# A change to a kernel

A Trainium2 kernel in raw Bass. Each change is traced through the code before it is run; then its result is given, and at the end why.

## The inputs

From the reference program:

~~~python
D_MODEL = 1024
BATCH = 1
SEQ = 128
DEPTH = 2
DEC_BATCH = 1
DEC_SEQ = 256
PAST_LEN = 128
GRID_W = 64
N_EVEN = (DEPTH + 1) // 2
N_ODD = DEPTH // 2
D_A = D_MODEL // 2
D_B = D_MODEL - D_A
A_HEADS = 4
A_DK = D_A // A_HEADS
A_DV = D_A // A_HEADS
B_HEADS = 8
B_DH = D_B // B_HEADS
NA_ROWS = 8
NA_COLS = 16
CHUNK = 32
Q_BLOCK = 128
CONV_W = 3
D_FF = ((8 * D_MODEL // 3 + 127) // 128) * 128
N_MOD = 9
AB_IN = 5 * D_A + 3 * D_B
EPS = 1e-6
LB_MAX = 1.0 - 1e-4
kernel_name = "hybrid_hgrn2_natten_shortconv_diffusion_step"
_drawn_inputs = setup_inputs
def setup_inputs(seed: int = 0) -> dict:
    key = jax.random.key(seed)
    ks = jax.random.split(key, 24)
    D = D_MODEL
    def nrm(k, shape, s):
        return jax.random.normal(k, shape, jnp.float32) * s
    return {
        'x_prompt': nrm(ks[0], (BATCH, SEQ, D), 1.0),
        'x_sample': nrm(ks[1], (DEC_BATCH, DEC_SEQ, D), 1.0),
        'c': nrm(ks[2], (DEC_BATCH, D), 1.0),
        'state_hgrn': nrm(ks[3], (DEC_BATCH, N_EVEN, 2, A_HEADS, A_DK, A_DV), 0.5),
        'cache_k': nrm(ks[4], (DEC_BATCH, N_EVEN, B_HEADS, PAST_LEN, B_DH), 1.0),
        'cache_v': nrm(ks[5], (DEC_BATCH, N_EVEN, B_HEADS, PAST_LEN, B_DH), 1.0),
        'c_ctx': nrm(ks[6], (D,), 1.0),
        'mod_w': nrm(ks[7], (DEPTH, D, N_MOD * D), D ** -0.5),
        'mod_b': nrm(ks[8], (DEPTH, N_MOD * D), 0.02),
        'norm_pre': 1.0 + nrm(ks[9], (DEPTH, 3, D), 0.02),
        'norm_post': 1.0 + nrm(ks[10], (DEPTH, 3, D), 0.02),
        'ffn_w_in': nrm(ks[11], (DEPTH, 2, D, 2 * D_FF), D ** -0.5),
        'ffn_w_out': nrm(ks[12], (DEPTH, 2, D_FF, D), D_FF ** -0.5),
        'ab_w_in': nrm(ks[13], (N_EVEN, D, AB_IN), D ** -0.5),
        'ab_w_out': nrm(ks[14], (N_EVEN, D_A + D_B, D), (D_A + D_B) ** -0.5),
        'a_lb': nrm(ks[15], (N_EVEN, 2, D_A), 1.0),
        'a_gnorm': 1.0 + nrm(ks[16], (N_EVEN, A_DV), 0.02),
        'b_rpb': nrm(ks[17], (N_EVEN, B_HEADS, 2 * NA_ROWS - 1, 2 * NA_COLS - 1), 0.1),
        'cv_w_in': nrm(ks[18], (N_ODD, D, 3 * D), D ** -0.5),
        'cv_conv': nrm(ks[19], (N_ODD, CONV_W, D), CONV_W ** -0.5),
        'cv_w_out': nrm(ks[20], (N_ODD, D, D), D ** -0.5),
    }
def setup_inputs(seed=0):
    import zlib
    import numpy as np
    out = dict(_drawn_inputs(seed))
    spreads = {}
    factors = {'norm_post': 2.95, 'a_gnorm': 4.979, 'b_rpb': 5.025}
    for name, (base, spread) in spreads.items():
        noise = np.random.default_rng([zlib.crc32(name.encode()), seed]).standard_normal(out[name].shape)
        drawn = base * np.exp(spread * noise) if base else spread * noise
        out[name] = __import__('jax').numpy.asarray(drawn.astype(out[name].dtype))
    for name, factor in factors.items():
        out[name] = (out[name] * factor).astype(out[name].dtype)
    return out
~~~

## The kernel

This version passes the check below. Parts that the changes do not touch are left out, as marked.

~~~python
from contextlib import ExitStack
import numpy as np
import concourse.bass as bass
from concourse import mybir
P = 128
D_MODEL, SEQ, DEC_SEQ, DEPTH = 1024, 128, 256, 2
NT = SEQ + DEC_SEQ
GROUPS = ((0, SEQ), (SEQ, NT))
KD = D_MODEL // P
D_FF = 2816
KF = D_FF // P
D_A = D_MODEL // 2
HEADS_A, HEADS_B, DH = 4, 8, 64
AB_IN = 8 * D_A
GRID_W, NA_COLS, NA_ROWS, ROWS = 64, 16, 8, DEC_SEQ // 64
RPB_W, RPB_H = 2 * NA_COLS - 1, 2 * NA_ROWS - 1
TOKS = NT // P
# ... lines 18 to 22 left out
RING = 6
# ... lines 24 to 30 left out
PAR_MOD, PAR_PRE, PAR_POST, PAR_CONV, PAR_LB, PAR_GN, PAR_COND = 0, 144, 192, 240, 264, 272, 273
# ... lines 32 to 37 stand in the diff
    masks = np.zeros((P, 2 * LEVELS, P // 2), np.int32)
    for lv in range(LEVELS):
        b = 1 << lv
# ... lines 41 to 50 left out
    return np.eye(P, dtype=np.float32), masks, window[order], flip
def plan():
    stages, slot, split, mod = {}, 0, 0, 0
    kinds = []
    def add(name, n, kind):
        nonlocal slot, split, mod
        stages[name] = dict(a=slot, m=split, q=mod, n=n)
        slot += n
        for _ in range(n):
            if kind == "split":
                split += 1
# ... lines 62 to 75 stand in the diff
          identity, level_masks, window_mask, flip_scaled,
          y_prompt, y_sample, state_new, cache_k_new, cache_v_new, upto=6):
    stages, kinds = plan()
    ctx = ExitStack()
    with ctx:
        def sb(name, shape, dt=F32):
            return ctx.enter_context(nc.sbuf_tensor(name, shape, dt))
        def sem(name):
            return ctx.enter_context(nc.semaphore(name))
        X = sb("X", [P, KD, NT])
        RAW = sb("RAW", [P, RING, 8, 256])
        WH = sb("WH", [P, 4, 8, P], F32R)
        WL = sb("WL", [P, 4, 8, P], F32R)
        TT = sb("TT", [P, 4, NT])
        SQ = sb("SQ", [P, 2, NT])
        ACC = sb("ACC", [P, NT])
        ROOT = sb("ROOT", [P, NT])
        RSTD = sb("RSTD", [P, NT])
        IDENT = sb("IDENT", [P, P])
        ONES = sb("ONES", [P, P])
        LMASK = sb("LMASK", [P, 2 * LEVELS, P // 2], I32)
# ... lines 97 to 103 stand in the diff
        LBT = sb("LBT", [P, 4, 8])
        SMALL = sb("SMALL", [P, 3, 4])
        EPSC = sb("EPSC", [P, 1])
        with nc.sbuf_tensor("OUTF", [P, KD, NT], F32) as OUTF:
            pass
        HH = sb("HH", [P, KD, NT], F32R)
        HL = sb("HL", [P, KD, NT], F32R)
# ... lines 111 to 124 left out
        BQ, BK, BV = mix(0, 4, NT), mix(W15, 4, NT), mix(2 * W15, TOKS, 512)
        BIAS = mix(3 * W15, 6, GRID_W)
        CKT, CV = mix(3 * W15 + 384, 4, P), mix(3 * W15 + 896, HEADS_B, DH)
        AT0 = 3 * W15 + 1408
        QF, KFW, FF, FB, KBW, V, G = (mix(AT0 + i * W15, 4, NT) for i in range(7))
        VT = mix(AT0 + 5 * W15, TOKS, 512)
        CKR = TT[:, :, :].rearrange("p a b -> p (a b)")[:, 0:512]
        QB = BK
        ATT = mix(2 * W15, UNITS, P)
        ST = mix(3 * W15 + 384, 8, P)
        OUTM = mix(AT0 + 2 * W15, KD, NT)
        KS = TT[:, :, :].rearrange("p a b -> p (a b)").rearrange("p (u t) -> p u t", u=UNITS)
        KTOK = TT[:, :, :].rearrange("p a b -> p (a b)")[:, 0:1024].rearrange("p (h j t) -> p h j t", h=2, j=4)
        KOUT = SQ[:, :, :].rearrange("p a b -> p (a b)")[:, 0:512]
        CB, CG = mix(0, KD, PADDED), mix(KD * PADDED, KD, PADDED)
# ... lines 140 to 143 left out
        PS = TT[:, 0:1, :].rearrange("p a (t n) -> p (a t) n", t=3)
        bank = [ctx.enter_context(nc.psum_tensor(f"bank{i}", [P, 512], F32)) for i in range(8)]
        raw_landed = [sem(f"raw_landed{i}") for i in range(RING)]
        setup_landed = sem("setup_landed")
        x_landed = sem("x_landed")
        half_hi = sem("half_hi")
# ... lines 150 to 155 stand in the diff
        par_ready = sem("par_ready")
        cond_ready = sem("cond_ready")
        lb_step = sem("lb_step")
        const_set = sem("const_set")
# ... lines 160 to 173 left out
        out_done = sem("out_done")
        sq_added = sem("sq_added")
        delta = sem("delta")
        proj_out = sem("proj_out")
# ... lines 178 to 193 left out
        def ring_at(st, j):
            return (stages[st]["a"] + j) % RING, (stages[st]["a"] + j) // RING
        def src_of(st, n):
# ... lines 197 to 204 stand in the diff
            if kind == "ffn":
                if st.startswith("in"):
                    return cols(ffn_w_in[f // 2, f % 2], (n // 2) * 256 + (n % 2) * D_FF), 8
                q, r = divmod(n, 3)
# ... lines 209 to 214 left out
        AB_ORDER = [10, 11, 12, 13, 14, 15, 0, 1, 6, 7, 2, 3, 4, 5, 8, 9]
        def used(st, n, b):
            return 4 + 2 * (stages[st]["m"] + n) + b + 1
        def split_act(e, st, jj, nk, i=0):
# ... lines 219 to 222 left out
                def half(b=b):
                    if b == 0:
                        e.wait_ge(raw_landed[p], (i + uses + 1) * 16)
                    e.wait_ge(half_used, i * 12 + (2 * m + b + 1))
                    e.activation(WH[:, (2 * m + b) % 4, 0:nk, :], RAW[:, p, 0:nk, b * P:(b + 1) * P],
                                 ACT.Copy).then_inc(half_hi, 1)
                yield_b.append(half)
            return yield_b
        def split_dve(e, st, jj, nk, i=0):
# ... lines 232 to 235 left out
                def half(b=b):
                    k = (2 * m + b) % 4
                    e.wait_ge(half_hi, i * 12 + (2 * m + b + 1))
                    e.tensor_tensor(WL[:, k, 0:nk, :], RAW[:, p, 0:nk, b * P:(b + 1) * P],
                                    WH[:, k, 0:nk, :].bitcast(F32), ALU.subtract).then_inc(half_ready, 1)
                out.append(half)
            return out
        def out_nk(st, n):
            kind = SUBLAYERS[int(st[-1])][0]
            return min(8, KF - 8 * (n % 3)) if kind == "ffn" and st.startswith("out") else 8
        def ahead(e, split, s, part, n):
            st, n2 = f"{part}{s}", n + 2
            if n2 >= stages[st]["n"]:
                if part == "out":
                    return [lambda: None] * 2
                st, n2 = f"out{s}", n2 - stages[st]["n"]
            return split(e, st, n2, out_nk(st, n2))
        def ffn_pairs(e, body):
# ... lines 254 to 258 left out
        def pe_half(e, st, jj, xh, xl, nk, out, first, last, i=0, h_wait=None):
            H = 2 * stages[st]["m"] + jj
# ... lines 261 to 269 left out
        def cols3(t):
            return t[:, 0:NT]
# ... lines 272 to 282 left out
        def _(sp):
# ... lines 284 to 308 left out
            def load(st, jj, src, nk, i=0):
                p, _ = ring_at(st, jj)
                return sp.dma_start(RAW[:, p, 0:nk, :], src).then_inc(raw_landed[p], 16)
            def wait_ring(g):
                if g >= RING:
                    kind, m, q = kinds[g - RING]
                    if kind == "split":
                        sp.wait_ge(half_ready, 2 * m)
# ... lines 317 to 323 stand in the diff
                        wait_ring(d["a"] + n)
                        load(st, n, *src_of(st, n))
                    w = ffn_w_in[SUBLAYERS[int(st[-1])][1] // 2, SUBLAYERS[int(st[-1])][1] % 2]
# ... lines 327 to 338 left out
                        load(st, n, *src_of(st, n))
# ... lines 340 to 345 stand in the diff
            pool.wait_ge(setup_landed, 16 * 14)
# ... lines 347 to 362 left out
            for lv in range(LEVELS):
                b = 1 << lv
                for w in range(2):
# ... lines 366 to 368 left out
                    else:
                        pool.wait_ge(lvl_t, 2 * (lv - 1) + w + 1)
                    k = halves((KFW, KBW)[w], b)[:, :, w, :]
                    pool.tensor_tensor(k, k, total((FF, FB)[w], b, 1 - w), ALU.mult).then_inc(lvl_k, 1)
# ... lines 373 to 383 stand in the diff
                               scale=1.0 / n_in).then_inc(root_done, 1)
            def pre(s):
                for pp in range(4):
                    act.wait_ge(x_ready, 4 * s + pp + 1)
                    if pp >= 2:
# ... lines 389 to 396 stand in the diff
                        a = act.activation(HH[:, d, t0:t1], TT[:, d % 2, t0:t1], ACT.Identity,
                                           bias=MOD[:, 24 * s + d, g:g + 1], scale=CA[:, s, d, g:g + 1])
                    a.then_inc(h_hi, 1)
                for n in range(2):
                    for half in split_act(act, f"in{s}", n, 8):
                        half()
            def out_tile(s, OUT, st, n, b, d):
                act.wait_ge(half_used, used(st, n, b))
                if d >= 2:
# ... lines 406 to 412 stand in the diff
                a.then_inc(out_done, 1)
            def post(s):
                root(bank[0], D_MODEL, (stat_done, 5 * s + 5))
            def ffn(s):
                f, st = SUBLAYERS[s][1], f"in{s}"
                def pair(i, j):
# ... lines 419 to 421 left out
                    for b in range(2):
# ... lines 423 to 425 left out
                        act.activation(TT[:, b, :], cols3(bank[b]), ACT.Silu).then_inc(silu_done, 1)
                    nxt[1][0]()
                    nxt[1][1]()
                    for b in range(2):
                        act.wait_ge(gated, i * 6 + (2 + base + b + 1))
# ... lines 431 to 459 stand in the diff
                act.activation(CKT.rearrange("p a b -> p (a b)"), bank[6][:], ACT.Copy).then_inc(ctx_ready, 1)
                act.wait_ge(proj_out, 12)
                act.dma_start(cache_v_new[0, 0].rearrange("h t d -> t h d"),
                              BV[:, 0, :].rearrange("p (h d) -> p h d", h=HEADS_B)).then_inc(kv_stored, 16)
                for step in range(24 + 3):
# ... lines 465 to 474 left out
                    if 0 <= u < 24:
# ... lines 476 to 479 left out
                        act.activation(SQ[:, u % 2, 0:n], bank[6][:, 0:n], ACT.Copy).then_inc(p_copied, 1)
                    u = step - 3
                    if 0 <= u < 24 and u % 6 == 5:
                        act.wait_ge(pv_done, u + 1)
# ... lines 484 to 489 stand in the diff
                act.dma_start(cache_k_new[0, 0].rearrange("h t d -> t h d"),
                              KOUT.rearrange("p (h d) -> p h d", h=HEADS_B)).then_inc(kv_stored, 16)
                act.wait_ge(proj_out, 32)
                for w, (z, k) in enumerate(((FF, KFW), (FB, KBW))):
                    act.activation(k, z, ACT.Sigmoid, scale=-1.0).then_inc(sig_done, 1)
# ... lines 495 to 508 stand in the diff
                    if h == 0:
# ... lines 510 to 516 left out
                    act.activation(SQ[:, h % 2, :], cols3(bank[OB[h]]), ACT.Square).then_inc(o_sq, 1)
                    act.activation(FF[:, h, :], cols3(bank[OB[h]]), ACT.Copy).then_inc(o_copied, 1)
# ... lines 519 to 525 stand in the diff
                act.wait_ge(state_stored, 32)
                for n in range(4):
                    for half in ahead(act, split_act, s, "out", n):
                        half()
                    for b in range(2):
                        out_tile(s, OUTM, f"out{s}", n, b, 2 * n + b)
            def odd(s):
                for tau in range(24):
                    if tau % 2 == 0:
                        for half in ahead(act, split_act, s, "in", tau // 2):
                            half()
                    d = tau % 8
                    if tau < 16:
                        act.wait_ge(half_used, used(f"in{s}", tau // 2, tau % 2))
                        dst = (CB if tau < 8 else CG)[:, d, :]
# ... lines 541 to 550 left out
                for n in range(4):
                    for half in ahead(act, split_act, s, "out", n):
# ... lines 553 to 558 stand in the diff
                post(s)
                if s < upto - 1:
# ... lines 561 to 567 left out
        def _(dve):
# ... lines 569 to 584 left out
            dve.tensor_scalar(LBT[:, 3, :], LBT[:, 2, :], -1.0, 1.0, ALU.mult, ALU.add).then_inc(lb_step, 1)
            for d in range(KD):
                dve.wait_ge(tp_done, 2 + d)
                x = dve.tensor_copy(X[:, d, :], cols3(bank[1 + d % 4]))
                if d % 2:
# ... lines 590 to 620 stand in the diff
                        dve.wait_ge(h_full, 8 * s + d - 1)
                    dve.tensor_tensor(TT[:, d % 2, :], X[:, d, :], RSTD[:], ALU.mult).then_inc(h_scaled, 1)
# ... lines 623 to 659 left out
            def ffn(s):
                f, st = SUBLAYERS[s][1], f"in{s}"
                def pair(i, j):
# ... lines 663 to 667 left out
                    for b in range(2):
# ... lines 669 to 672 left out
                        dve.tensor_tensor(TT[:, 2 + b, :], TT[:, b, :], cols3(bank[2 + b]),
                                          ALU.mult).then_inc(gated, 1)
                    for b in range(2):
                        dve.wait_ge(act_hi, i * 6 + (base + b + 1))
                        at = bass.ds(i * 6 + (j + b), 1)
                        dve.tensor_tensor(AL[:, at, :], TT[:, 2 + b:3 + b, :], AH[:, at, :].bitcast(F32),
# ... lines 679 to 685 stand in the diff
                    if n % 3 == 2:
                        for b in range(2):
# ... lines 688 to 696 stand in the diff
                    u = step
# ... lines 698 to 747 left out
                for lv in range(LEVELS):
                    b = 1 << lv
                    for w in range(2):
# ... lines 751 to 765 left out
                        else:
                            dve.wait_ge(lvl_t, 2 * (lv - 1) + w + 1)
                        qh = halves(q, b)[:, :, 1 - w, :]
                        dve.tensor_tensor(qh, qh, total(f, b, w), ALU.mult).then_inc(lvl_q, 1)
                        dve.wait_ge(lvl_k, 2 * lv + w + 1)
# ... lines 771 to 776 stand in the diff
                    dve.wait_ge(st_mm, h + 1)
                    B = bank[3 + h % 2]
# ... lines 779 to 785 left out
                for h in range(HEADS_A):
# ... lines 787 to 789 left out
                    dve.tensor_tensor(FF[:, h, :], FF[:, h, :], RSTD[:], ALU.mult).then_inc(o_step, 1)
                    dve.wait_ge(o_step, 4 * h + 2)
                    dve.scalar_tensor_tensor(FF[:, h, :], FF[:, h, :], PAR[:, PAR_GN:PAR_GN + 1], G[:, h, :],
                                             ALU.mult, ALU.mult).then_inc(o_step, 1)
                    dve.wait_ge(cat_hi, 4 + h + 1)
                    dve.tensor_tensor(HL[:, h, :], FF[:, h, :], HH[:, h, :].bitcast(F32),
                                      ALU.subtract).then_inc(o_step, 1)
                for n_ in range(4):
                    for half in ahead(dve, split_dve, s, "out", n_):
                        half()
                    for b in range(2):
                        add_square(s, 2 * n_ + b)
            def odd(s):
                for t in (CB, CG, U):
                    for at in (0, SEQ + 1, PADDED - 1):
                        x = dve.memset(t[:, :, at:at + 1], 0.0)
# ... lines 806 to 841 left out
                for n in range(4):
                    for half in ahead(dve, split_dve, s, "out", n):
                        half()
# ... lines 845 to 850 stand in the diff
                {"ffn": ffn, "even": even, "odd": odd}[kind](s)
# ... lines 852 to 858 stand in the diff
                    dve.tensor_copy(XS[:, t, b * 512:(b + 1) * 512], bank[(2 * t + b) % 4 + 4][:]) \
                        .then_inc(y_copied, 1)
        @block.tensor
        def _(pe):
            pe.sem_inc(half_used, 4)
            pe.wait_ge(setup_landed, 16 * 14)
            for t in range(3):
                n = min(P, PAR_ROWS - t * P)
                mm = pe.transpose(bank[0][:, t * P:t * P + n], PS[0:n, t, :], IDENT[0:n, 0:n])
            mm.then_inc(tp_done, 1)
            pe.wait_ge(x_landed, 48)
            for d in range(KD):
                if d >= 4:
                    pe.wait_ge(delta, (d - 4) // 2 + 1) if d % 2 == 0 else pe.wait_ge(x_ready, (d - 4) // 2 + 1)
# ... lines 873 to 889 stand in the diff
                    pe.wait_ge(xsq_done, 4 * s + pp + 1)
                    for b in range(2):
                        src = SQ[:, b, :] if pp % 2 == 0 else TT[:, 2 + b, :]
                        mm = pe.matmul(cols3(bank[1]), ONES[:], src, start=(pp + b == 0), stop=(pp == 3 and b == 1))
# ... lines 894 to 897 left out
            def ffn(s):
                f, st = SUBLAYERS[s][1], f"in{s}"
                def pair(i, j):
                    base = 22 * f + j
# ... lines 902 to 905 left out
                    for b in range(2):
                        pe.wait_ge(gated, i * 6 + (base + b + 1))
# ... lines 908 to 915 stand in the diff
                        r = j % 3
                        for b in range(2):
# ... lines 918 to 922 left out
                            pe_half(pe, st, 2 * j + b, lambda kk: AH[:, 8 * r + kk, :],
                                    lambda kk: AL[:, 8 * r + kk, :], out_nk(st, j), cols3(bank[4 + t]),
                                    r == 0, r == 2, i)
# ... lines 926 to 931 stand in the diff
                        pe.wait_ge(out_done, 8 * s + d + 1)
                        pe_half(pe, f"out{s}", d, hh, hl, 8, cols3(bank[4 + d % 4]), True, True)
            def even(s):
                def proj(tau):
                    if tau >= 4:
                        pe.wait_ge(proj_out, tau - 3)
                    part = AB_ORDER[tau // 2] // 2
                    if part not in (3, 7):
# ... lines 940 to 956 stand in the diff
                for ht in range(4):
                    mm = pe.transpose(bank[6][:, ht * P:(ht + 1) * P], CKR[:, ht * P:(ht + 1) * P], IDENT[:])
# ... lines 959 to 965 stand in the diff
                        h, i = divmod(u, 3)
                        ht, pb = h // 2, DH * (h % 2)
                        S = bank[4 + u % 2]
# ... lines 969 to 991 left out
                    if 0 <= u < 24:
# ... lines 993 to 1000 left out
                        for t, v in enumerate(vals):
                            mm = pe.matmul(out, v, SQ[:, u % 2, t * P:(t + 1) * P], start=(t == 0),
                                           stop=(t == len(vals) - 1))
# ... lines 1004 to 1014 stand in the diff
                                   start=True, stop=True)
                    if u % 4 == 3:
                        mm.then_inc(diag_mm, 1)
                for lv in range(LEVELS):
                    b = 1 << lv
                    for w in range(2):
# ... lines 1021 to 1023 left out
                        else:
                            pe.wait_ge(lvl_q, 2 * (lv - 1) + w + 1)
                            pe.wait_ge(lvl_k, 2 * (lv - 1) + w + 1)
                            pe.wait_ge(lvl_out, 4 * (lv - 1) + 2 * w + 2)
                        for u in range(UNITS):
                            rhs = unit(q, u).rearrange("p (m w i) -> p m w i", w=2, i=b)[:, :, 1 - w, :]
                            out = bank[3 + 2 * w + u // 6][:, (u % 6) * 64:(u % 6 + 1) * 64]
# ... lines 1031 to 1036 stand in the diff
                    if h < HEADS_A:
# ... lines 1038 to 1044 stand in the diff
                        pe.wait_ge(k_copied, g + 1)
                        if g >= 2:
                            pe.wait_ge(st_ready, 4 * (g - 1))
                        for j, blk in enumerate((0, 1, 0, 2)):
                            mm = pe.matmul(bank[3 + g % 2][:, j * P:(j + 1) * P], KTOK[:, g % 2, j, :],
                                           VT[:, blk, g * P:(g + 1) * P], start=True, stop=True)
                        mm.then_inc(st_mm, 1)
                for h in range(HEADS_A):
                    pe.wait_ge(st_ready, 4 * h + 4)
                    O = bank[OB[h]]
                    for t in range(TOKS):
                        out = O[:, t * P:(t + 1) * P]
                        terms = [(VT[:, t, h * P:(h + 1) * P], ATT[:, TOKS * h + t, :])]
                        if t > 0:
                            first = (ST[:, h, :], KFW[:, h, P:2 * P])
                            last = (ST[:, 4 + h, :], KBW[:, h, P:2 * P])
                            terms.append((first[t - 1], QF[:, h, t * P:(t + 1) * P]))
                            terms.append((last[2 - t], QB[:, h, t * P:(t + 1) * P]))
# ... lines 1063 to 1073 stand in the diff
                out_small(s)
            def odd(s):
# ... lines 1076 to 1082 left out
                pe.wait_ge(cat_ready, 4 + KD)
                out_small(s)
            pe.sem_inc(silu_done, 2)
# ... lines 1086 to 1101 stand in the diff
                    if 2 * t + b >= 4:
                        pe.wait_ge(y_copied, 2 * t + b - 3)
                    for d in range(4):
                        mm = pe.transpose(bank[(2 * t + b) % 4 + 4][:, d * P:(d + 1) * P],
# ... lines 1106 to 1121 left out
    for i, shape in enumerate(_OUTS):
# ... lines 1123 to 1126 left out
~~~

## The check

Each version is built for the chip and then run in the instruction-level simulator with its race detector on. The run must end, and the outputs must be finite and agree with the reference within bounds. A version can fail by a data race, a semaphore race, a deadlock, NaN or inf, wrong values, a read of memory that it has not written, or a refusal by the build. The simulator fills memory that was never written with NaN and refuses most reads of bytes that still belong to an earlier tile.

## Change 1, to the kernel above

~~~diff
--- before.py
+++ after.py
@@ -32,6 +32,13 @@
 PAR_ROWS = 289
 SUBLAYERS = (("ffn", 0), ("even", 0), ("ffn", 1), ("ffn", 2), ("odd", 0), ("ffn", 3))
 HALF = (0.5, 1.0, 0.5, 0.5, 1.0, 0.5)
+BUBBLE = ("modB", "modD", "modE", "modF", "modG")
+MOD_GROUPS = {"mod0": 2, "modA": 2, "modB": 1, "modC": 9, "modD": 1, "modE": 1, "modF": 1, "modG": 1}
+def first_group(st):
+    names = list(MOD_GROUPS)
+    return sum(MOD_GROUPS[n] for n in names[:names.index(st)])
+MOD_BANK = [7 - g % 2 for g in range(18)]
+MOD_BANK[5:8] = [2, 3, 2]
 def constants():
     s = np.arange(P)[:, None]
     c = np.arange(P // 2)[None, :]
@@ -62,14 +69,14 @@
             else:
                 mod += 1
             kinds.append((kind, split, mod))
-    add("mod0", 8, "mod")
+    add("mod0", 4 * MOD_GROUPS["mod0"], "mod")
     for s, (kind, _) in enumerate(SUBLAYERS):
         add(f"in{s}", {"ffn": 22, "even": 16, "odd": 12}[kind], "split")
-        if s == 0:
-            add("mod1", 12, "mod")
+        if s < 2:
+            add(("modA", "modC")[s], 4 * MOD_GROUPS[("modA", "modC")[s]], "mod")
         add(f"out{s}", {"ffn": 12, "even": 4, "odd": 4}[kind], "split")
         if s < 5:
-            add(f"mod{s + 2}", 12 if s < 4 else 4, "mod")
+            add(BUBBLE[s], 4 * MOD_GROUPS[BUBBLE[s]], "mod")
     return stages, kinds
 def trunk(nc, x_prompt, x_sample, c, state_hgrn, cache_k, cache_v, c_ctx, mod_w, mod_b, norm_pre, norm_post,
           ffn_w_in, ffn_w_out, ab_w_in, ab_w_out, a_lb, a_gnorm, b_rpb, cv_w_in, cv_conv, cv_w_out,
@@ -97,7 +104,8 @@
         WINDOW = sb("WINDOW", [P, GRID_W])
         FLIP = sb("FLIP", [P, P])
         PAR = sb("PAR", [P, NT])
-        COND = sb("COND", [P, KD, 2])
+        COND = sb("COND", [P, KD, 32])
+        ROWS = sb("ROWS", [P, 256])
         MOD = sb("MOD", [P, 144, 2])
         CA = sb("CA", [P, 6, KD, 2])
         CC = sb("CC", [P, 6, KD, 2])
@@ -150,6 +158,9 @@
         half_ready = sem("half_ready")
         half_used = sem("half_used")
         mod_used = sem("mod_used")
+        mod_rows = sem("mod_rows")
+        mod_turned = sem("mod_turned")
+        mod_cols = sem("mod_cols")
         coef_ready = sem("coef_ready")
         coef_step = sem("coef_step")
         tp_done = sem("tp_done")
@@ -197,8 +208,7 @@
             def cols(w, col, k0=0, k1=8):
                 return w.rearrange("(k p) n -> p k n", p=P)[:, k0:k1, bass.ds(col, 256)]
             if st.startswith("mod"):
-                b = int(st[3:])
-                t = (0 if b == 0 else 24 * b - 8) + 2 * n
+                t = 8 * first_group(st) + 2 * n
                 return cols(mod_w[t // 72], (t % 72) * P), 8
             s = int(st[-1])
             kind, f = SUBLAYERS[s]
@@ -317,7 +327,7 @@
                     else:
                         sp.wait_ge(mod_used, q)
             for st, d in stages.items():
-                if int(st[-1]) >= (max(upto, 1) + 1 if st.startswith("mod") else upto):
+                if not st.startswith("mod") and int(st[-1]) >= upto or st == BUBBLE[min(upto, 5) - 1] and upto < 6:
                     break
                 if st.startswith("in") and SUBLAYERS[int(st[-1])][0] == "ffn":
                     for n in range(RING):
@@ -340,6 +350,7 @@
         @block.gpsimd
         def _(pool):
             pool.memset(ONES[:], 1.0)
+            pool.memset(COND[:], 0.0)
             pool.memset(EPSC[:], EPS).then_inc(const_set, 1)
             if upto < 2:
                 return
@@ -373,11 +384,23 @@
         @block.scalar
         def _(act):
             act.wait_ge(par_ready, 1)
-            act.activation(COND[:], PAR[:, PAR_COND:PAR_COND + 16].rearrange("p (g k) -> p k g", g=2),
+            act.wait_ge(const_set, 1)
+            act.activation(COND[:, :, 0:2], PAR[:, PAR_COND:PAR_COND + 16].rearrange("p (g k) -> p k g", g=2),
                            ACT.Silu).then_inc(cond_ready, 1)
             act.wait_ge(lb_step, 1)
             act.activation(LBT[:, 0, :], LBT[:, 1, :], ACT.Exp).then_inc(lb_step, 1)
-            act.wait_ge(const_set, 1)
+            def mod_rows_out(g):
+                B = bank[MOD_BANK[g]]
+                act.wait_ge(mod_used, 4 * g + 4)
+                if g >= 1:
+                    act.wait_ge(mod_turned, g)
+                act.activation(ROWS[:], B[:, 0:256], ACT.Copy).then_inc(mod_rows, 1)
+            def mod_cols_out(g):
+                B = bank[MOD_BANK[g]]
+                act.wait_ge(mod_turned, g + 1)
+                act.activation(MOD[:, 8 * g:8 * g + 8, :].rearrange("p (q h) g -> p h q g", h=2),
+                               B[:, 0:16].rearrange("p (h q g) -> p h q g", h=2, q=4),
+                               ACT.Copy).then_inc(mod_cols, 1)
             def root(src, n_in, when):
                 act.wait_ge(*when)
                 act.activation(ROOT[:], cols3(src), ACT.Sqrt, bias=EPSC[:, 0:1],
@@ -389,8 +412,12 @@
                         act.wait_ge(stat_done, 5 * s + pp - 1)
                     act.activation(SQ[:] if pp % 2 == 0 else TT[:, 2:4, :], X[:, 2 * pp:2 * pp + 2, :],
                                    ACT.Square).then_inc(xsq_done, 1)
+                if s:
+                    mod_rows_out(first_group(BUBBLE[s - 1]))
                 root(bank[1], D_MODEL, (stat_done, 5 * s + 4))
-                act.wait_ge(coef_ready, s + 1)
+                if s:
+                    mod_cols_out(first_group(BUBBLE[s - 1]))
+                act.wait_ge(coef_ready, 3 * s + 2)
                 for d in range(KD):
                     act.wait_ge(h_scaled, 8 * s + d + 1)
                     for g, (t0, t1) in enumerate(GROUPS):
@@ -406,7 +433,7 @@
                     act.wait_ge(sq_added, 8 * s + d - 1)
                 act.activation(SQ[:, d % 2, :], cols3(bank[4 + d % 4]), ACT.Square).then_inc(out_sq, 1)
                 if d == 0:
-                    act.wait_ge(coef_ready, s + 2)
+                    act.wait_ge(coef_ready, 3 * s + 3)
                 for g, (t0, t1) in enumerate(GROUPS):
                     a = act.activation(OUT[:, d, t0:t1], bank[4 + d % 4][:, t0:t1], ACT.Copy,
                                        scale=CC[:, s, d, g:g + 1])
@@ -431,29 +458,34 @@
                         act.activation(AH[:, bass.ds(i * 6 + (j + b), 1), :], TT[:, 2 + b:3 + b, :],
                                        ACT.Copy).then_inc(act_hi, 1)
                 ffn_pairs(act, pair)
+                if s == 0:
+                    mod_rows_out(2)
+                    mod_cols_out(2)
+                    mod_rows_out(3)
+                    mod_cols_out(3)
                 for n in range(12):
                     for half in ahead(act, split_act, s, "out", n):
                         half()
                     if n % 3 == 2:
                         for b in range(2):
                             out_tile(s, OUTF, f"out{s}", n, b, 2 * (n // 3) + b)
-            def proj_tile(s, tau, dst, base):
-                act.wait_ge(half_used, used(f"in{s}", tau // 2, tau % 2))
-                act.activation(dst, bank[tau % 4][:, 0:NT] if len(dst.shape) == 2 else
-                               bank[tau % 4][:, 0:NT].rearrange("p (t n) -> p t n", t=TOKS),
-                               ACT.Copy).then_inc(proj_out, 1)
             def even(s):
                 def proj(tau):
-                    if tau % 2 == 0:
-                        for half in ahead(act, split_act, s, "in", tau // 2):
-                            half()
-                    t = AB_ORDER[tau // 2] * 2 + tau % 2
-                    part, q = divmod(t, 4)
+                    ahead(act, split_act, s, "in", tau // 2)[tau % 2]()
+                    part, q = divmod(AB_ORDER[tau // 2] * 2 + tau % 2, 4)
                     if part in (3, 7):
-                        dst = (VT if part == 3 else BV)[:, :, q * P:(q + 1) * P]
-                    else:
-                        dst = {0: QF, 1: FF, 2: FB, 4: G, 5: BQ, 6: BK}[part][:, q, :]
-                    proj_tile(s, tau, dst, 0)
+                        dst = (VT if part == 3 else BV)[:, :, (q // 2) * 256:(q // 2) * 256 + 256]
+                        act.wait_ge(half_used, used(f"in{s}", tau // 2, 1))
+                        B = bank[tau % 4]
+                        if tau % 2 == 0:
+                            a = act.activation(dst[:, 0:2, :], B[:].rearrange("p (t n) -> p t n", t=2), ACT.Copy)
+                        else:
+                            a = act.activation(dst[:, 2, :], B[:, 0:256], ACT.Copy)
+                        a.then_inc(proj_out, 1)
+                        return
+                    dst = {0: QF, 1: FF, 2: FB, 4: G, 5: BQ, 6: BK}[part][:, q, :]
+                    act.wait_ge(half_used, used(f"in{s}", tau // 2, tau % 2))
+                    act.activation(dst, cols3(bank[tau % 4]), ACT.Copy).then_inc(proj_out, 1)
                 for tau in range(12):
                     proj(tau)
                 act.wait_ge(ctx_turned, 1)
@@ -484,6 +516,9 @@
                         act.activation(BQ[:, u // 6, :], cols3(bank[7]), ACT.Copy).then_inc(ob_done, 1)
                     if step < 20:
                         proj(12 + step)
+                g0 = first_group("modC")
+                mod_rows_out(g0)
+                mod_cols_out(g0)
                 act.wait_ge(kout_turned, 1)
                 act.activation(KOUT, bank[6][:], ACT.Copy).then_inc(kout_ready, 1)
                 act.wait_ge(kout_ready, 1)
@@ -495,14 +530,21 @@
                     act.wait_ge(sig_done, 2 * w + 1)
                     act.activation(z, z, ACT.Sigmoid).then_inc(sig_done, 1)
                 act.activation(TT[:], G, ACT.Sigmoid).then_inc(sig_done, 1)
+                mod_rows_out(g0 + 1)
+                mod_cols_out(g0 + 1)
                 for ht in range(4):
                     act.activation(HH[:, 4 + ht, :], BQ[:, ht, :], ACT.Copy).then_inc(cat_hi, 1)
+                mod_rows_out(g0 + 2)
+                mod_cols_out(g0 + 2)
+                for g in range(g0 + 3, g0 + 9):
+                    mod_rows_out(g)
+                    mod_cols_out(g)
                 act.wait_ge(kv_stored, 32)
                 for h in range(HEADS_A):
                     act.wait_ge(k_turned, h + 1)
                     if h >= 2:
                         act.wait_ge(st_mm, h - 1)
-                    act.activation(KTOK[:, h % 2].rearrange("p j t -> p (j t)"), bank[7][:],
+                    act.activation(KTOK[:, h % 2].rearrange("p j t -> p (j t)"), bank[5][:],
                                    ACT.Copy).then_inc(k_copied, 1)
                 for h in range(HEADS_A):
                     act.wait_ge(st_ready, 4 * h + 4)
@@ -519,7 +561,7 @@
                     act.wait_ge(o_stat, h + 1)
                     if h >= 1:
                         act.wait_ge(o_step, 4 * (h - 1) + 1)
-                    act.activation(ROOT[:], cols3(bank[6 + h % 2]), ACT.Sqrt, bias=EPSC[:, 0:1],
+                    act.activation(ROOT[:], cols3(bank[(6, 3)[h % 2]]), ACT.Sqrt, bias=EPSC[:, 0:1],
                                    scale=1.0 / P).then_inc(o_root, 1)
                     act.wait_ge(o_step, 4 * h + 3)
                     act.activation(HH[:, h, :], FF[:, h, :], ACT.Copy).then_inc(cat_hi, 1)
@@ -553,6 +595,10 @@
                         half()
                     for b in range(2):
                         out_tile(s, OUTC, f"out{s}", n, b, 2 * n + b)
+            mod_rows_out(0)
+            mod_cols_out(0)
+            mod_rows_out(1)
+            mod_cols_out(1)
             pre(0)
             for s in range(upto):
                 {"ffn": ffn, "even": even, "odd": odd}[SUBLAYERS[s][0]](s)
@@ -590,31 +636,32 @@
                     x.then_inc(x_ready, 1)
                 else:
                     x.then_inc(delta, 1)
-            def coefficients(b):
-                t0, n = (0, 16) if b == 0 else (24 * b - 8, 24 if b < 6 else 8)
-                dve.wait_ge(mod_used, stages[f"mod{b}"]["q"] + stages[f"mod{b}"]["n"])
-                dve.tensor_tensor(MOD[:, t0:t0 + n, :], bank[4][:, 0:2 * n].rearrange("p (t g) -> p t g", g=2),
-                                  PAR[:, t0:t0 + n].rearrange("p (t g) -> p t g", g=1).broadcast_to([P, n, 2]),
-                                  ALU.add).then_inc(coef_step, 1)
-                dve.wait_ge(coef_step, b + 1)
-                def factor(out, s, at, add, mult, norm):
-                    gain = PAR[:, norm + 8 * s:norm + 8 * s + 8].rearrange("p (t g) -> p t g", g=1)
-                    return dve.scalar_tensor_tensor(out[:, s, :, :], MOD[:, 24 * s + at:24 * s + at + 8, :],
-                                                    add if add is not None else mult,
-                                                    gain.broadcast_to([P, 8, 2]),
-                                                    ALU.add if add is not None else ALU.mult, ALU.mult)
-                if b > 0:
-                    last = factor(CC, b - 1, 16, None, HALF[b - 1], PAR_POST)
-                if b < 6:
-                    last = factor(CA, b, 8, 1.0, None, PAR_PRE)
-                last.then_inc(coef_ready, 1)
+            def coefficients(g):
+                m = MOD[:, 8 * g:8 * g + 8, :]
+                dve.wait_ge(mod_cols, g + 1)
+                dve.tensor_tensor(m, m, PAR[:, 8 * g:8 * g + 8].rearrange("p (t g) -> p t g", g=1)
+                                  .broadcast_to([P, 8, 2]), ALU.add).then_inc(coef_step, 1)
+                dve.wait_ge(coef_step, g + 1)
+                b, part = divmod(g, 3)
+                if part == 0:
+                    dve.sem_inc(coef_ready, 1)
+                    return
+                norm = (PAR_PRE if part == 1 else PAR_POST) + 8 * b
+                gain = PAR[:, norm:norm + 8].rearrange("p (t g) -> p t g", g=1).broadcast_to([P, 8, 2])
+                if part == 1:
+                    c_ = dve.scalar_tensor_tensor(CA[:, b], m, 1.0, gain, ALU.add, ALU.mult)
+                else:
+                    c_ = dve.scalar_tensor_tensor(CC[:, b], m, HALF[b], gain, ALU.mult, ALU.mult)
+                c_.then_inc(coef_ready, 1)
             def rstd(n):
                 dve.wait_ge(root_done, n)
                 dve.reciprocal(RSTD[:], ROOT[:]).then_inc(rstd_done, 1)
                 dve.wait_ge(rstd_done, n)
             def pre(s):
                 rstd(2 * s + 1)
-                dve.wait_ge(coef_ready, s + 1)
+                if s:
+                    coefficients(first_group(BUBBLE[s - 1]))
+                dve.wait_ge(coef_ready, 3 * s + 2)
                 def scaled(d):
                     if d >= 2:
                         dve.wait_ge(h_hi, 8 * s + d - 1)
@@ -679,7 +726,8 @@
                                           ALU.subtract).then_inc(act_ready, 1)
                 ffn_pairs(dve, pair)
                 if s == 0:
-                    coefficients(1)
+                    coefficients(2)
+                    coefficients(3)
                 for n in range(12):
                     for half in ahead(dve, split_dve, s, "out", n):
                         half()
@@ -688,9 +736,7 @@
                             add_square(s, 2 * (n // 3) + b)
             def even(s):
                 def proj(tau):
-                    if tau % 2 == 0:
-                        for half in ahead(dve, split_dve, s, "in", tau // 2):
-                            half()
+                    ahead(dve, split_dve, s, "in", tau // 2)[tau % 2]()
                 for tau in range(12):
                     proj(tau)
                 for step in range(24 + 3):
@@ -771,6 +817,8 @@
                         dve.wait_ge(lvl_q, 2 * lv + w + 1)
                         tl, tr = halves(f, b)[:, :, 0, 0:1], halves(f, b)[:, :, 1, 0:1]
                         dve.tensor_tensor(tl, tl, tr, ALU.mult).then_inc(lvl_t, 1)
+                for g in range(first_group("modC"), first_group("modD")):
+                    coefficients(g)
                 dve.wait_ge(state_landed, 16)
                 dve.wait_ge(lvl_t, 2 * LEVELS)
                 for h in range(HEADS_A):
@@ -845,6 +893,7 @@
                     for b in range(2):
                         add_square(s, 2 * n + b)
             coefficients(0)
+            coefficients(1)
             pre(0)
             for s in range(upto):
                 kind = SUBLAYERS[s][0]
@@ -852,7 +901,6 @@
                 post(s, {"ffn": OUTF, "even": OUTM, "odd": OUTC}[kind])
                 if s < upto - 1:
                     pre(s + 1)
-                    coefficients(s + 2)
             for t in range(TOKS):
                 for b in range(2):
                     dve.wait_ge(tp_done, 9 + 2 * t + b + 1)
@@ -873,17 +921,32 @@
                 for t in range(TOKS):
                     mm = pe.transpose(bank[1 + d % 4][:, t * P:(t + 1) * P], XS[:, t, d * P:(d + 1) * P], IDENT[:])
                 mm.then_inc(tp_done, 1)
-            def mod_slots(b, n0, n1):
-                st = f"mod{b}"
-                for n in range(n0, n1):
-                    p, uses = ring_at(st, n)
-                    pe.wait_ge(raw_landed[p], 16 * (uses + 1))
-                    for half in range(2):
-                        t = 2 * n + half
-                        for kk in range(KD):
-                            mm = pe.matmul(bank[4][:, 2 * t:2 * t + 2], RAW[:, p, kk, half * P:(half + 1) * P],
-                                           COND[:, kk, :], start=(kk == 0), stop=(kk == KD - 1))
-                    mm.then_inc(mod_used, 1)
+            def mod_slot(st, n):
+                k = 4 * first_group(st) + n
+                g, q = divmod(k, 4)
+                p, uses = ring_at(st, n)
+                if q == 0 and g >= 2:
+                    pe.wait_ge(mod_cols, g - 1)
+                pe.wait_ge(raw_landed[p], 16 * (uses + 1))
+                for kk in range(KD):
+                    mm = pe.matmul(bank[MOD_BANK[g]][32 * q:32 * q + 32, 0:256], COND[:, kk, :],
+                                   RAW[:, p, kk, :], start=(kk == 0), stop=(kk == KD - 1))
+                mm.then_inc(mod_used, 1)
+            def mod_turn(g):
+                pick = IDENT[:].rearrange("p (q r) -> p q r", r=32)[:, :, 0:2]
+                B = bank[MOD_BANK[g]]
+                pe.wait_ge(mod_rows, g + 1)
+                for h in range(2):
+                    mm = pe.matmul(B[:, 8 * h:8 * h + 8].rearrange("p (q g) -> p q g", g=2),
+                                   ROWS[:, h * P:(h + 1) * P], pick, start=True, stop=True)
+                mm.then_inc(mod_turned, 1)
+            def mod_stage(st):
+                g0 = first_group(st)
+                for n in range(stages[st]["n"]):
+                    mod_slot(st, n)
+                    if n >= 4 and n % 4 == 2:
+                        mod_turn(g0 + n // 4 - 1)
+                mod_turn(g0 + stages[st]["n"] // 4 - 1)
             def pre_stats(s):
                 pe.wait_ge(const_set, 1)
                 for pp in range(4):
@@ -908,8 +971,8 @@
                         pe_half(pe, st, 2 * j + 2 + b, hh, hl, 8, cols3(bank[2 + b]), True, True, i)
                 ffn_pairs(pe, pair)
                 if s == 0:
-                    mod_slots(1, 0, 12)
-                pe.wait_ge(coef_ready, s + 2)
+                    mod_stage("modA")
+                pe.wait_ge(mod_cols, first_group(BUBBLE[s]) if s < 5 else 18)
                 st = f"out{s}"
                 def quarter_pair(i):
                     for j in range(6):
@@ -926,6 +989,7 @@
                 with pe.Fori(0, 2) as i:
                     quarter_pair(i)
             def out_small(s):
+                pe.wait_ge(mod_cols, first_group(BUBBLE[s]))
                 for n in range(4):
                     for b in range(2):
                         d = 2 * n + b
@@ -940,17 +1004,20 @@
                         pe_half(pe, f"in{s}", tau, hh, hl, 8, cols3(bank[tau % 4]), True, True,
                                 h_wait=8 * s if tau == 0 else None)
                         return
-                    H = 2 * stages[f"in{s}"]["m"] + tau
-                    pe.wait_ge(half_ready, H + 1)
-                    for t in range(TOKS):
-                        out = bank[tau % 4][:, t * P:(t + 1) * P]
+                    j = tau // 2
+                    H = 2 * (stages[f"in{s}"]["m"] + j)
+                    k = H % 4
+                    pe.wait_ge(half_ready, H + 2)
+                    for t in ((0, 1), (2,))[tau % 2]:
+                        out = bank[tau % 4][:, (t % 2) * 256:(t % 2) * 256 + 256].rearrange("p (b n) -> p b n", b=2)
                         tok = slice(t * P, (t + 1) * P)
                         for kk in range(KD):
-                            pe.matmul(out, HH[:, kk, tok], WH[:, H % 4, kk, :], start=(kk == 0), stop=False)
-                            pe.matmul(out, HL[:, kk, tok], WH[:, H % 4, kk, :], start=False, stop=False)
-                            mm = pe.matmul(out, HH[:, kk, tok], WL[:, H % 4, kk, :], start=False,
+                            pe.matmul(out, HH[:, kk, tok], WH[:, k:k + 2, kk, :], start=(kk == 0), stop=False)
+                            pe.matmul(out, HL[:, kk, tok], WH[:, k:k + 2, kk, :], start=False, stop=False)
+                            mm = pe.matmul(out, HH[:, kk, tok], WL[:, k:k + 2, kk, :], start=False,
                                            stop=(kk == KD - 1))
-                    mm.then_inc(half_used, 1)
+                    if tau % 2:
+                        mm.then_inc(half_used, 2)
                 for tau in range(12):
                     proj(tau)
                 pe.wait_ge(ctx_landed, 32)
@@ -959,7 +1026,15 @@
                 mm.then_inc(ctx_turned, 1)
                 pe.wait_ge(proj_out, 12)
                 pe.wait_ge(ctx_ready, 1)
-                pe.wait_ge(coef_ready, 3)
+                filled = [0]
+                g0 = first_group("modC")
+                def fill(count):
+                    for _ in range(count):
+                        n = filled[0]
+                        filled[0] += 1
+                        mod_slot("modC", n)
+                        if n % 4 == 2 and n // 4 not in (0, 3):
+                            mod_turn(g0 + n // 4 - 1)
                 for step in range(24 + 3):
                     u = step
                     if u < 24:
@@ -1004,11 +1079,17 @@
                         mm.then_inc(pv_done, 1)
                     if step < 20:
                         proj(12 + step)
+                    else:
+                        pe.wait_ge(proj_out, 32)
+                        fill(1)
                 for ht in range(4):
                     mm = pe.transpose(bank[6][:, ht * P:(ht + 1) * P], BK[:, ht, 0:P], IDENT[:])
                 mm.then_inc(kout_turned, 1)
                 def unit(t, u):
                     return t[:, u // TOKS, (u % TOKS) * P:(u % TOKS + 1) * P]
+                fill(5)
+                mod_turn(g0 + 2)
+                pe.wait_ge(mod_cols, g0 + 3)
                 pe.wait_ge(prep, 21)
                 for u in range(UNITS):
                     mm = pe.matmul(bank[u // 4][:, (u % 4) * P:(u % 4 + 1) * P], KS[:, u, :], unit(QF, u),
@@ -1031,6 +1112,9 @@
                             mm = pe.matmul(out.rearrange("p (m i) -> p m i", i=b), unit(k, u), rhs,
                                            start=True, stop=True)
                         mm.then_inc(lvl_mm, 1)
+                        fill((2 if w else 1) + (w == 0 and lv < 3))
+                assert filled[0] == stages["modC"]["n"]
+                mod_turn(g0 + 8)
                 pe.wait_ge(lvl_k, 2 * LEVELS)
                 pe.wait_ge(lvl_out, 4 * LEVELS)
                 for h in range(HEADS_A + 1):
@@ -1038,7 +1122,7 @@
                         if h >= 1:
                             pe.wait_ge(k_copied, h)
                         for j, (k, blk) in enumerate(((KFW, 0), (KFW, 1), (KBW, 0), (KBW, 2))):
-                            mm = pe.transpose(bank[7][:, j * P:(j + 1) * P], k[:, h, blk * P:(blk + 1) * P], IDENT[:])
+                            mm = pe.transpose(bank[5][:, j * P:(j + 1) * P], k[:, h, blk * P:(blk + 1) * P], IDENT[:])
                         mm.then_inc(k_turned, 1)
                     g = h - 1
                     if g >= 0:
@@ -1063,11 +1147,12 @@
                         for n, (l, r) in enumerate(terms):
                             mm = pe.matmul(out, l, r, start=(n == 0), stop=(n == len(terms) - 1))
                     mm.then_inc(o_mm, 1)
+                pe.wait_ge(mod_cols, first_group("modD"))
                 for h in range(HEADS_A):
                     pe.wait_ge(o_sq, h + 1)
                     if h >= 2:
                         pe.wait_ge(o_root, h - 1)
-                    pe.matmul(cols3(bank[6 + h % 2]), ONES[:], SQ[:, h % 2, :], start=True, stop=True) \
+                    pe.matmul(cols3(bank[(6, 3)[h % 2]]), ONES[:], SQ[:, h % 2, :], start=True, stop=True) \
                         .then_inc(o_stat, 1)
                 pe.wait_ge(cat_ready, 4)
                 pe.wait_ge(o_step, 16)
@@ -1086,16 +1171,17 @@
             pe.sem_inc(out_done, 4)
             pe.wait_ge(cond_ready, 1)
             pe.wait_ge(x_ready, 4)
-            mod_slots(0, 0, 8)
+            mod_stage("mod0")
             pre_stats(0)
             for s in range(upto):
                 {"ffn": ffn, "even": even, "odd": odd}[SUBLAYERS[s][0]](s)
                 post_stats(s)
                 if s < upto - 1:
-                    n = stages[f"mod{s + 2}"]["n"]
-                    mod_slots(s + 2, 0, n // 2)
+                    pe.wait_ge(out_done, 4 + 8 * (s + 1))
+                    for n in range(4):
+                        mod_slot(BUBBLE[s], n)
                     pre_stats(s + 1)
-                    mod_slots(s + 2, n // 2, n)
+                    mod_turn(first_group(BUBBLE[s]))
             pe.wait_ge(x_ready, 4 * upto + 4)
             for t in range(TOKS):
                 for b in range(2):
~~~

### Trace

1. Hunks in order.
 - Constants: `BUBBLE`, `MOD_GROUPS` (2+2+1+9+1+1+1+1 = 18 groups), `MOD_BANK`.
 - `plan()`: `modA` (8 slots) between `in0` and `out0`, `modC` (36) between `in1` and `out1`, 4 slots after every sublayer but the last.
 - Buffers: `COND` to [P, 8, 32], new `ROWS` [P, 256].
 - Semaphores `mod_rows`, `mod_turned`, `mod_cols`.
 - `src_of` column index and the SP stop condition.
 - Pool: memset of `COND`.
 - ACT: `mod_rows_out`, `mod_cols_out`, the new `proj`, k transposes read from bank 5, o statistics from banks 6 and 3.
 - DVE: `coefficients(g)`, one half per `proj`.
 - PE: `mod_slot`, `mod_turn`, `mod_stage`, `fill`, 256-wide token projections, new waits on `mod_cols`.

2. Group numbers: mod0 = 0,1; modA = 2,3; modB = 4; modC = 5..13; modD = 14; modE = 15; modF = 16; modG = 17. Banks: 0→7, 1→6, 2→7, 3→6, 4→7, 5→2, 6→3, 7→2, 8→7, 9→6, ..., 13→6, 14→7. Neighbouring groups never share a bank. Reuse is guarded by `pe.wait_ge(mod_cols, g - 1)`: group 7 waits for 6, so group 5 has left bank 2.

3. Is the new matmul legal and correct? The stationary operand `COND[:, kk, :]` has 32 columns and the output is `[32*q:32*q+32, 0:256]`. The PSUM page of the Trainium skill says `first_mm` clears the bank only on the quadrants written, so the four slots do not disturb each other. `mod_turn` uses `pick` [128, 4, 2], which selects rows 32q+g. Its output (q g), per h, matches the "p (h q g)" reading in `mod_cols_out`, and lands in MOD column 8g+2q+h. `src_of` gives t = 8*first_group+2n, the same column. Rows 2..31 of each quadrant are zero from the memset, so no NaN enters.

4. Is `COND` initialised before use? Pool writes it before the EPSC memset that raises `const_set`; ACT now waits for `const_set` before writing columns 0:2, and PE waits for `cond_ready`. Each Q7 core takes its share in order, and completion joins all eight. No gap there.

5. `coef_ready` counts. s=0 needs 2: groups 0,1. Its out needs 3: group 2. s=1 pre needs 5: group 4, issued in `pre(1)`. s=1 out needs 6: group 5, from modC. s=5 out needs 18: group 17, issued in `pre(5)`. The plain `dve.sem_inc` for part 0 follows a wait on `coef_step`, so the MOD sum has completed. The numbers agree.

6. Bubbles: PE runs four slots, `pre_stats`, then `mod_turn`. ACT does the squares, `mod_rows_out`, `root`, `mod_cols_out`. ACT's rows need only `mod_used`, raised before `pre_stats`; the turn needs only `mod_rows`. No cycle. Banks 4..7 are released by `pe.wait_ge(out_done, 4 + 8 * (s + 1))`.

7. Ring positions, because a stage moved. mod0 0..7, in0 8..29, modA 30..37, out0 38..49, modB 50..53, in1 54..69, modC 70..105, out1 106..109. The SP loads in this order, and position x may load only when x-6 is used.

8. Does look-ahead cross modA? Near the end of in0, ACT splits out0 slots 0 and 1, positions 38 and 39. They need positions 32 and 33, modA slots 2 and 3. PE reaches these with `mod_slot` before its first `mod_turn` (after n=6). Its wait at n=4 is `mod_cols >= 2`, met at the start. ACT therefore unblocks and reaches `mod_rows_out(2)`.

9. The same question for modC, with `ahead` printed whole: `st, n2 = f"{part}{s}", n + 2`, and if `n2 >= stages[st]["n"]` the stage becomes `out{s}`. `proj(tau)` on ACT calls `ahead(act, split_act, s, "in", tau // 2)[tau % 2]()` first.
 - tau=0: in1 slot 2, half 0.
 - tau=12 (step 0): in1 slot 8.
 - tau=27 (step 15): slot 15, half 1, the last of in1.
 - tau=28 (step 16): n=14, n2 = 16 >= 16, so out1 slot 0, half 0.
 Half 0 executes `e.wait_ge(raw_landed[p], (i + uses + 1) * 16)`. Position 106 is p = 4, uses = 17, so it waits for `raw_landed[4] >= 288`.

10. When can that be met? The 18th landing in ring 4 is position 106 itself, whose load follows `wait_ring(106)`. That looks at position 100, kind mod, and runs `sp.wait_ge(mod_used, q)`. Mod slots before 70: 8+8+4 = 20. Position 100 is modC slot 30, the 51st mod slot, so q = 51. PE must have run 31 modC slots.

11. Where does PE run them? Every `mod_slot("modC", n)` is inside `fill`. The first call is in the step loop: `if step < 20: proj(12 + step)`, `else: pe.wait_ge(proj_out, 32)` then `fill(1)`. So `mod_used` stays at 20 until `proj_out` is 32. The printed `proj_out` increments are ACT's, one per `proj(tau)`, and each comes after the `ahead` call. With ACT stopped at the head of tau=28, 28 have been given (0..27).

12. Could another path free it? PE itself cannot get past step 20, whose wait is `proj_out >= 32`. Even without that wait, the step loop needs ACT's softmax copies (`p_copied`), and the loop offers only 7 fills (steps 20..26) against 31 needed. The next `fill(5)` gives 12; then PE waits for `mod_cols >= g0 + 3`, which ACT supplies only after its whole loop. DVE also splits the half only after `half_hi` from ACT. The SP cannot load 106 ahead, since 100 must first be loaded into and consumed from the same buffer.
 The cycle: ACT (tau=28) → SP load 106 → PE modC slots → `proj_out` 32 → ACT tau=28..31. In the old plan nothing stood between in1 and out1, so position a(out1) needed only in1 slot 10.

13. The rest, briefly. WH pair index: H is even, so k is 0 or 2 and `k:k+2` stays within 4 slots; the moving size is 256. Fill total: 7 + 5 + levels, where each level gives 1+2 and the first three add 1; with LEVELS = 7, 21+3 = 24, and 36 in all matches the assert. LEVELS' own definition is not printed. The name `ROWS` shadows the module integer inside `trunk`; its uses there, if any, are in left-out lines, so no verdict rests on it. SBUF growth is about 2 KiB per partition; the total cannot be formed.

14. Forecast: the cycle in steps 9 to 12 does not depend on timing, and it is met in sublayer 1 before any output is written. Everything earlier (mod0, modA, modB) closes. The shadowed `ROWS` is a lesser possibility of a build refusal. The expected result is a deadlock.

Verdict before the run: it deadlocks (chance of passing: 4 in 100).

### Result

The version deadlocked.

~~~text
DeadlockException: Deadlock detected!
simulate(): machine quiescent with 17 timeline(s) still parked — deadlock:
  core 0 I-1417: parked on SemWait { wait: SyncWait { sync_type: semaphore, id: 104, ant_name: Some("raw_landed4"), wait_mode: sem_ge_imm, wait_value: Some(288), wait_reg: None }, receive_overhead_ns: 4 }
  core 0 I-251: parked on SemWait { wait: SyncWait { sync_type: semaphore, id: 111, ant_name: Some("mod_used"), wait_mode: sem_ge_imm, wait_value: Some(21), wait_reg: None }, receive_overhead_ns: 0 }
  core 0 I-3637: parked on SemWait { wait: SyncWait { sync_type: semaphore, id: 108, ant_name: Some("half_hi"), wait_mode: sem_ge_imm, wait_value: Some(101), wait_reg: None }, receive_overhead_ns: 7 }
[cut]
~~~

## Trying a fix

Steps 9 to 12 found it: I-1417's `raw_landed4` 288 is position 106; I-251's `mod_used` 21 and I-3637's `half_hi` 101 belong to its cycle. The message is cut. The `out1` splits must follow modC. Separately, level matmuls use bank 6; groups 9, 11, 13 must leave it.

~~~diff
--- before.py
+++ after.py
@@ -39,5 +39,5 @@
     return sum(MOD_GROUPS[n] for n in names[:names.index(st)])
 MOD_BANK = [7 - g % 2 for g in range(18)]
-MOD_BANK[5:8] = [2, 3, 2]
+MOD_BANK[5:14] = [2, 3, 2] + [7] * 6
 def constants():
     s = np.arange(P)[:, None]
@@ -472,5 +472,6 @@
             def even(s):
                 def proj(tau):
-                    ahead(act, split_act, s, "in", tau // 2)[tau % 2]()
+                    if tau < 28:
+                        ahead(act, split_act, s, "in", tau // 2)[tau % 2]()
                     part, q = divmod(AB_ORDER[tau // 2] * 2 + tau % 2, 4)
                     if part in (3, 7):
@@ -540,4 +541,7 @@
                     mod_rows_out(g)
                     mod_cols_out(g)
+                for n in (14, 15):
+                    for half in ahead(act, split_act, s, "in", n):
+                        half()
                 act.wait_ge(kv_stored, 32)
                 for h in range(HEADS_A):
@@ -737,5 +741,6 @@
             def even(s):
                 def proj(tau):
-                    ahead(dve, split_dve, s, "in", tau // 2)[tau % 2]()
+                    if tau < 28:
+                        ahead(dve, split_dve, s, "in", tau // 2)[tau % 2]()
                 for tau in range(12):
                     proj(tau)
@@ -820,4 +825,7 @@
                 for g in range(first_group("modC"), first_group("modD")):
                     coefficients(g)
+                for n in (14, 15):
+                    for half in ahead(dve, split_dve, s, "in", n):
+                        half()
                 dve.wait_ge(state_landed, 16)
                 dve.wait_ge(lvl_t, 2 * LEVELS)
@@ -927,5 +935,5 @@
                 p, uses = ring_at(st, n)
                 if q == 0 and g >= 2:
-                    pe.wait_ge(mod_cols, g - 1)
+                    pe.wait_ge(mod_cols, g if MOD_BANK[g] == MOD_BANK[g - 1] else g - 1)
                 pe.wait_ge(raw_landed[p], 16 * (uses + 1))
                 for kk in range(KD):
@@ -1034,6 +1042,8 @@
                         filled[0] += 1
                         mod_slot("modC", n)
-                        if n % 4 == 2 and n // 4 not in (0, 3):
+                        if n in (6, 10):
                             mod_turn(g0 + n // 4 - 1)
+                        elif n >= 12 and n % 4 == 3:
+                            mod_turn(g0 + n // 4)
                 for step in range(24 + 3):
                     u = step
@@ -1115,5 +1125,4 @@
                         fill((2 if w else 1) + (w == 0 and lv < 3))
                 assert filled[0] == stages["modC"]["n"]
-                mod_turn(g0 + 8)
                 pe.wait_ge(lvl_k, 2 * LEVELS)
                 pe.wait_ge(lvl_out, 4 * LEVELS)
~~~

`proj_out` reaches 32 without position 106, and both engines split `out1` slots 0 and 1 after all modC groups. Groups 8 to 13 take bank 7 one at a time: each turns after its fourth slot, and the next waits for its `mod_cols`. The fills still total 36. The remaining risk is a bank clash through `OB` or waits in left-out lines, or another fault further on that the deadlock hid, so a pass is likely but not sure. Chance of passing: 66 in 100.

The patched version passed the check.

The run confirms that the patched version ends with correct outputs and no reported race; it was not run on a chip. Moving the two `out1` splits behind the modC groups cures the deadlock, at the cost of their look-ahead during attention. The bank hunks were not tested alone. For groups 9 to 13 they give up the overlap of one group's slots with the previous group's turn. The splits might also stand just before the output loops of the even sublayer.

## Why change 1 failed

`wait_ring` decides the case: position x loads only after x − 6 is used. Before the change `out1` followed `in1` directly in the ring, so the last look-ahead of `in1` needed only slots of `in1` that were already split.

A second fault stood behind the deadlock. PSUM data that one user still has to read may not be overwritten by another. The level matmuls write `bank[3 + 2 * w + u // 6]`, which is bank 6 for w = 1 and u ≥ 6, while `fill` placed the slots of groups 9, 11 and 13 in bank 6 between the levels. No run showed this fault by itself; it follows from the printed lines.

A chip would hang too: the Trainium skill's page on debugging hangs lists unsatisfiable semaphore waits as a cause.

The trace in hindsight. The forecast was right. Step 9 decided it, by following `ahead` past the end of `in1`; steps 10 to 12 closed the cycle. Step 10 looks at the wait for position 106 (q = 51), while the message shows the loader stopped earlier, at 21; step 11's count of 20 agrees with that. One statement is too strong: step 6 says that ACT's rows need only `mod_used`, but `mod_rows_out` also waits for `mod_turned` at g. The previous group has already met that wait, so the conclusion of step 6 stands. Step 2 checks the mod groups' banks only against each other, and so the trace missed that groups 9, 11 and 13 share bank 6 with the level matmuls.

Steps 9 and 10 took the ring wait partly through left-out lines, and the message confirms 288. Step 13 left LEVELS and the name `ROWS` open. The patched version keeps both, and its build and its assert on the fill total went through, which settles the possible refusal.

To carry over. When a new stage is inserted into a shared in-order ring, check every look-ahead that crosses it: the slot it waits for must not need the new stage's consumers, if those stand behind work that the waiting engine still owes. Check the banks of interleaved work against all the work it runs between, not only against its own neighbours.
